# A change to a kernel

A Trainium2 kernel in Tile. Each change is traced through the code before it is run; then its result is given, and at the end why.

## The inputs

From the reference program:

~~~python
D_MODEL = 2048
BATCH = 1
SEQ = 256
DEPTH = 4
CHUNK = 64
N_MIXERS = 3
HEAD_DIM = 128
MIX_WIDTH = (3 * D_MODEL) // 4
MIX_HEADS = MIX_WIDTH // HEAD_DIM
MEM_WIDTH = D_MODEL // 4
MEM_HEADS = MEM_WIDTH // HEAD_DIM
BRANCH_WIDTH = MIX_WIDTH + MEM_WIDTH
N_MEM = 256
GMLP_GROUP = 128
Q_BLOCK = 128
DIFF_HEAD_DIM = HEAD_DIM // 2
REL_BUCKETS = 32
REL_MAX_DIST = 128
EPS = 1e-6
NEG = -1e30
A_IN = 2 * MIX_WIDTH + MEM_WIDTH + BRANCH_WIDTH
B_IN = 3 * MIX_WIDTH + MIX_HEADS + MEM_WIDTH + BRANCH_WIDTH
C_IN = 3 * MIX_WIDTH + MEM_WIDTH + BRANCH_WIDTH
N_A = (DEPTH + 2) // 3
N_B = (DEPTH + 1) // 3
N_C = DEPTH // 3
kernel_name = 'hybrid_gmlp_fox_diffattn_memory_trunk'
_drawn_inputs = setup_inputs
def setup_inputs(seed: int = 0) -> dict:
    key = jax.random.key(seed)
    it = iter(jax.random.split(key, 32))
    nrm = lambda shape, s: s * jax.random.normal(next(it), shape, jnp.float32)
    gain = lambda shape: 1.0 + 0.05 * jax.random.normal(next(it), shape, jnp.float32)
    din = D_MODEL ** -0.5
    return {
        'x': nrm((BATCH, SEQ, D_MODEL), 1.0),
        'mem': nrm((BATCH, N_MEM, D_MODEL), 1.0),
        'mem_norm_g': gain((D_MODEL,)),
        'rel_bias': nrm((REL_BUCKETS, MIX_HEADS), 0.5),
        'norm_g': gain((DEPTH, D_MODEL)),
        'w_mem_kv': nrm((DEPTH, D_MODEL, 2 * MEM_WIDTH), din),
        'mem_q_norm_g': gain((DEPTH, HEAD_DIM)),
        'mem_k_norm_g': gain((DEPTH, HEAD_DIM)),
        'w_out': nrm((DEPTH, BRANCH_WIDTH, D_MODEL), 0.5 * BRANCH_WIDTH ** -0.5),
        'a_w_in': nrm((N_A, D_MODEL, A_IN), din),
        'a_ln_g': gain((N_A, MIX_WIDTH)),
        'a_ln_b': nrm((N_A, MIX_WIDTH), 0.02),
        'a_w_s': nrm((N_A, MIX_HEADS, GMLP_GROUP, GMLP_GROUP), GMLP_GROUP ** -0.5),
        'a_b_s': 1.0 + nrm((N_A, MIX_HEADS, GMLP_GROUP), 0.1),
        'b_w_in': nrm((N_B, D_MODEL, B_IN), din),
        'b_b_f': jax.random.uniform(next(it), (N_B, MIX_HEADS), jnp.float32, 1.0, 4.0),
        'b_q_norm_g': gain((N_B, HEAD_DIM)),
        'b_k_norm_g': gain((N_B, HEAD_DIM)),
        'c_w_in': nrm((N_C, D_MODEL, C_IN), din),
        'c_q_norm_g': gain((N_C, DIFF_HEAD_DIM)),
        'c_k_norm_g': gain((N_C, DIFF_HEAD_DIM)),
        'c_lam': nrm((N_C, 4, DIFF_HEAD_DIM), 0.1),
        'c_subln_g': gain((N_C, 2 * DIFF_HEAD_DIM)),
    }
def setup_inputs(seed=0):
    import zlib
    import numpy as np
    out = dict(_drawn_inputs(seed))
    spreads = {}
    factors = {'mem_norm_g': 8.0,
     'mem_q_norm_g': 8.0,
     'mem_k_norm_g': 8.0,
     'a_ln_g': 5.528,
     'a_ln_b': 8.0,
     'b_b_f': 2.684,
     'b_q_norm_g': 8.0,
     'b_k_norm_g': 8.0,
     'c_q_norm_g': 7.012,
     'c_k_norm_g': 7.361,
     'c_subln_g': 8.0}
    for name, (base, spread) in spreads.items():
        noise = np.random.default_rng([zlib.crc32(name.encode()), seed]).standard_normal(out[name].shape)
        drawn = base * np.exp(spread * noise) if base else spread * noise
        out[name] = __import__('jax').numpy.asarray(drawn.astype(out[name].dtype))
    for name, factor in factors.items():
        out[name] = (out[name] * factor).astype(out[name].dtype)
    return out
~~~

## The kernel

This version passes the check below.

~~~python
import math
from contextlib import ExitStack
import concourse.bass as bass
import concourse.tile as tile
from concourse import mybir
from concourse._compat import with_exitstack
from concourse.masks import make_identity
F32 = mybir.dt.float32
F32R = mybir.dt.float32r
BF16 = mybir.dt.bfloat16
AF = mybir.ActivationFunctionType
ALU = mybir.AluOpType
AX = mybir.AxisListType
ET = mybir.EngineType
PSUM = bass.MemoryType.PSUM
DRAM = bass.MemoryType.DRAM
P = 128
D = 2048
S = 256
DEPTH = 4
KT = D // P
CW = 512
HD = 128
NH = 12
EPS = 1e-6
NEG = -1e30
BIG = 3.0e38
BIAS_PITCH = 512
RAW_BUFS = 4
PART_BUFS = 4
LAM_LAYER = 2
LAM_INIT = 0.8 - 0.6 * math.exp(-0.3 * LAM_LAYER)
G_MQ, G_MK, G_BQ, G_BK, G_CQ, G_CK, G_SUB = 0, 4, 8, 9, 10, 11, 12
@with_exitstack
def trunk_kernel(
    ctx: ExitStack,
    tc: tile.TileContext,
    x: bass.AP,
    x_t: bass.AP,
    mem: bass.AP,
    mem_t: bass.AP,
    gk_in: bass.AP,
    gains_in: bass.AP,
    bf_in: bass.AP,
    lam_in: bass.AP,
    bs_in: bass.AP,
    ln_in: bass.AP,
    ws_in: bass.AP,
    rel_in: bass.AP,
    onehot_in: bass.AP,
    w_kv: bass.AP,
    w_a: bass.AP,
    w_b: bass.AP,
    w_c: bass.AP,
    w_f: bass.AP,
    w_o: bass.AP,
    out: bass.AP,
):
    nc = tc.nc
    const = ctx.enter_context(tc.tile_pool(name="const", bufs=1))
    wpool = ctx.enter_context(tc.tile_pool(name="wpool", bufs=3))
    act = ctx.enter_context(tc.tile_pool(name="act", bufs=1))
    heads = ctx.enter_context(tc.tile_pool(name="heads", bufs=2))
    tmp = ctx.enter_context(tc.tile_pool(name="tmp", bufs=2))
    small = ctx.enter_context(tc.tile_pool(name="small", bufs=32))
    dram = ctx.enter_context(tc.tile_pool(name="dram", bufs=1, space=DRAM))
    ps_acc = ctx.enter_context(tc.tile_pool(name="ps_acc", bufs=4, space=PSUM))
    ps_s = ctx.enter_context(tc.tile_pool(name="ps_s", bufs=2, space=PSUM))
    ps_t = ctx.enter_context(tc.tile_pool(name="ps_t", bufs=2, space=PSUM))
    ctx.enter_context(tc.manual_schedule(engines={ET.PE, ET.Activation, ET.DVE}))
    def piece_sequence():
        seq = []
        for i in range(DEPTH):
            for n in (1, 0):
                seq.append((w_kv[i, n], range(8)))
        for i in range(DEPTH):
            src = (w_a[i // 3], w_b, w_c)[i % 3]
            for n in range(11 if i % 3 == 0 else 14):
                seq.append((src[n], range(8)))
            for n in range(4):
                seq.append((w_o[i, n], range(8) if n else (0, 1, 2, 3, 6, 7, 4, 5)))
        return [(src, kp) for src, order in seq for kp in order]
    pieces = piece_sequence()
    raws, parts = {}, {}
    state = {"slot": 0, "raw": 0, "part": 0}
    def load_until(n):
        while state["raw"] < min(n, len(pieces)):
            src, kp = pieces[state["raw"]]
            raw = wpool.tile([P, 1024], F32, tag="raw", name="raw", bufs=RAW_BUFS)
            nc.sync.dma_start(
                raw.rearrange("p (a b) -> p a b", a=2), src[:, 2 * kp : 2 * kp + 2, :]
            )
            raws[state["raw"]] = raw
            state["raw"] += 1
    def split_until(n):
        while state["part"] < min(n, len(pieces)):
            load_until(state["part"] + 1)
            raw = raws.pop(state["part"])
            hi = wpool.tile([P, 1024], F32R, tag="whi", name="whi", bufs=PART_BUFS)
            lo = wpool.tile([P, 1024], F32R, tag="wlo", name="wlo", bufs=PART_BUFS)
            nc.scalar.copy(hi, raw)
            nc.vector.tensor_sub(lo, raw, hi.bitcast(F32))
            parts[state["part"]] = (hi, lo)
            state["part"] += 1
    tasks, fresh, late = [], [], []
    def spawn(gen):
        if next(gen, tasks) is not tasks:
            fresh.append(gen)
    def tick():
        for gen in list(tasks):
            if next(gen, tasks) is tasks:
                tasks.remove(gen)
        tasks.extend(fresh)
        fresh.clear()
    def run_late():
        todo = list(late)
        late.clear()
        for fn in todo:
            fn()
    def between_slots():
        tick()
        split_until(state["slot"] + PART_BUFS)
        load_until(state["slot"] + PART_BUFS + RAW_BUFS)
        run_late()
    def chunk_product(parts_of):
        acc = [
            ps_acc.tile([P, CW], F32, tag="acc", name=f"acc{t}") for t in range(2)
        ]
        for n in range(8):
            between_slots()
            slot = state["slot"]
            kp = pieces[slot][1]
            guard = 0
            while parts_of(kp) is None:
                assert (tasks or fresh) and guard < 100
                tick()
                run_late()
                guard += 1
            xh, xl = parts_of(kp)
            hi, lo = parts.pop(slot)
            for kk in range(2):
                first = n == 0 and kk == 0
                last = n == 7 and kk == 1
                wh = hi[:, kk * CW : (kk + 1) * CW]
                wl = lo[:, kk * CW : (kk + 1) * CW]
                for t in range(2):
                    c = slice(kk * S + t * P, kk * S + (t + 1) * P)
                    nc.tensor.matmul(acc[t], xh[:, c], wh, start=first, stop=False)
                    nc.tensor.matmul(acc[t], xh[:, c], wl, start=False, stop=False)
                    nc.tensor.matmul(acc[t], xl[:, c], wh, start=False, stop=last)
            state["slot"] += 1
        return acc
    gk = const.tile([P, 5 * KT], F32, name="gk")
    nc.gpsimd.dma_start(gk, gk_in)
    def new_parts(kind, kp):
        hi = act.tile([P, 2 * S], F32R, tag=f"{kind}h{kp}", name=f"{kind}h{kp}")
        lo = act.tile([P, 2 * S], F32R, tag=f"{kind}l{kp}", name=f"{kind}l{kp}")
        return hi, lo
    def scaled_split(hi, lo, src, gcol):
        for kk in range(2):
            c = slice(kk * S, (kk + 1) * S)
            g = gk[:, gcol + kk : gcol + kk + 1]
            nc.scalar.activation(hi[:, c], src[:, c], AF.Copy, scale=g)
            nc.vector.scalar_tensor_tensor(
                lo[:, c], src[:, c], g, hi[:, c].bitcast(F32), ALU.mult, ALU.subtract
            )
    def transposed_piece(src, kind, gbase, kp, dst):
        raw = tmp.tile([P, 2 * S], F32, tag="sq", name="xraw", bufs=2)
        nc.sync.dma_start(
            raw.rearrange("p (a b) -> p a b", a=2), src[:, 2 * kp : 2 * kp + 2, :]
        )
        hi, lo = new_parts(kind, kp)
        scaled_split(hi, lo, raw, gbase + 2 * kp)
        dst[kp] = (hi, lo)
    def load_transposed(src, kind, gbase, dst):
        for kp in range(KT // 2):
            transposed_piece(src, kind, gbase, kp, dst)
            yield
    bparts, xparts = [None] * 8, [None] * 8
    transposed_piece(mem_t, "b", 4 * KT, 0, bparts)
    load_until(1)
    transposed_piece(mem_t, "b", 4 * KT, 1, bparts)
    split_until(1)
    ident = const.tile([P, P], F32, name="ident")
    make_identity(nc, ident)
    expo = const.tile([P, 16], F32, name="expo")
    nc.vector.memset(expo, -0.5)
    gains = const.tile([P, 13], F32, name="gains")
    nc.gpsimd.dma_start(gains, gains_in)
    def rsqrt_mean(dst, sums, n, width):
        nc.vector.tensor_scalar(dst, sums, 1.0 / width, EPS, ALU.mult, ALU.add)
        nc.gpsimd.tensor_tensor(dst, dst, expo[:, :n], ALU.pow)
    def finish_rms(ss, r):
        nc.vector.tensor_reduce(r, ss, AX.X, ALU.add)
        rsqrt_mean(r, r, 2, D)
    def token_rms(src, r):
        ss = small.tile([P, 2, 4], F32, tag="ss", name="ss", bufs=2)
        for n in range(5):
            if n > 0:
                for t in range(2):
                    nc.scalar.activation(
                        xo[t], xo[t], AF.Square, accum_out=ss[:, t, n - 1 : n]
                    )
            if n < 4:
                xo = []
                for t in range(2):
                    row = tmp.tile([P, CW], F32, tag="tb", name="xo", bufs=4)
                    nc.gpsimd.dma_start(
                        row, src[t * P : (t + 1) * P, n * CW : (n + 1) * CW]
                    )
                    xo.append(row)
                yield
        late.append(lambda: finish_rms(ss, r))
    def square_rows(src, rcols):
        sqs = []
        for t in range(2):
            sq = tmp.tile([P, CW], F32, tag="sq", name="sq", bufs=2)
            if rcols is None:
                nc.scalar.activation(sq, src[t], AF.Square)
            else:
                nc.scalar.activation(sq, src[t], AF.Square, scale=rcols[:, t : t + 1])
            sqs.append(sq)
        return sqs
    def norm_factors(sqs, rcols, width):
        n = CW // width
        sc = small.tile([P, 2, 8], F32, tag="sc2", name="sc", bufs=4)
        for t in range(2):
            nc.vector.tensor_reduce(
                sc[:, t, :n], sqs[t].rearrange("p (a b) -> p a b", a=n), AX.X, ALU.add
            )
        nc.vector.tensor_scalar(sc[:, :, :n], sc[:, :, :n], 1.0 / width, EPS, ALU.mult, ALU.add)
        nc.gpsimd.tensor_tensor(
            sc[:, :, :n], sc[:, :, :n], expo.rearrange("p (a b) -> p a b", a=2)[:, :, :n],
            ALU.pow,
        )
        if rcols is not None:
            for t in range(2):
                nc.gpsimd.tensor_tensor(
                    sc[:, t, :n], sc[:, t, :n], rcols[:, t : t + 1].to_broadcast([P, n]),
                    ALU.mult,
                )
        return [sc[:, t, :n] for t in range(2)]
    def times_cols(dst, src, cols, n):
        w = CW // n
        nc.vector.tensor_tensor(
            dst.rearrange("p (a b) -> p a b", a=n),
            src.rearrange("p (a b) -> p a b", a=n),
            cols.unsqueeze(2).to_broadcast([P, n, w]),
            ALU.mult,
        )
    def norm_task(acc, rcols, gain, width, dst, done=None):
        sqs = square_rows(acc, rcols)
        sc = []
        late.append(lambda: sc.extend(norm_factors(sqs, rcols, width)))
        yield
        yield
        qn = []
        for t in range(2):
            q = tmp.tile([P, CW], F32, tag="tb", name="qn", bufs=4)
            times_cols(q, acc[t], sc[t], CW // width)
            qn.append(q)
        for t in range(2):
            yield
            tb = ps_t.tile([P, 4, P], F32, tag="t", name="tb")
            for i in range(4):
                nc.tensor.transpose(tb[:, i, :], qn[t][:, i * P : (i + 1) * P], ident)
            nc.scalar.activation(dst[:, :, t * P : (t + 1) * P], tb, AF.Copy, scale=gain)
        if done:
            done()
    def scaled_rows(acc, rcols, dst):
        for t in range(2):
            nc.scalar.activation(dst[:, t, :], acc[t], AF.Copy, scale=rcols[:, t : t + 1])
    mk_d = [dram.tile([P, 4 * S], F32, name=f"mk_d{i}") for i in range(DEPTH)]
    mv_d = [dram.tile([P, 2 * CW], F32, name=f"mv_d{i}") for i in range(DEPTH)]
    r_mem = act.tile([P, 2], F32, tag="r", name="r_mem", bufs=3)
    r_x = act.tile([P, 2], F32, tag="r", name="r_x", bufs=3)
    def rest_of_mem():
        for kp in range(2, 8):
            transposed_piece(mem_t, "b", 4 * KT, kp, bparts)
            yield
    spawn(rest_of_mem())
    for i in range(DEPTH):
        acc = chunk_product(lambda kp: bparts[kp])
        vv = heads.tile([P, 2, CW], F32, tag="vv", name="mvv")
        def store_values(i=i, acc=acc, vv=vv):
            scaled_rows(acc, r_mem, vv)
            nc.gpsimd.dma_start(mv_d[i], vv.rearrange("p a b -> p (a b)"))
        if i == 0:
            def first_values():
                yield from token_rms(mem, r_mem)
                yield
                store_values()
            spawn(first_values())
        else:
            store_values()
        if i == 2:
            spawn(load_transposed(x_t, "x", 0, xparts))
        if i == 3:
            spawn(token_rms(x, r_x))
        acc = chunk_product(lambda kp: bparts[kp])
        kt = heads.tile([P, 4, S], F32, tag="kT", name="mkt")
        def store_keys(i=i, kt=kt):
            nc.gpsimd.dma_start(mk_d[i], kt.rearrange("p a b -> p (a b)"))
        spawn(norm_task(acc, r_mem, gains[:, G_MK + i : G_MK + i + 1], HD, kt, store_keys))
    ident_b = const.tile([P, P], BF16, name="ident_b")
    nc.vector.tensor_copy(ident_b, ident)
    causal = const.tile([P, P], BF16, name="causal")
    nc.gpsimd.memset(causal, 0.0)
    nc.gpsimd.affine_select(
        causal, causal, pattern=[[-1, P]], compare_op=ALU.is_ge, fill=NEG, base=0,
        channel_multiplier=1,
    )
    bf = const.tile([NH, 1], F32, name="bf")
    nc.gpsimd.dma_start(bf, bf_in)
    bs = const.tile([P, 2 * NH], F32, name="bs")
    nc.gpsimd.dma_start(bs, bs_in)
    qgains = const.tile([P, 13], F32, name="qgains")
    nc.vector.tensor_scalar_mul(qgains, gains, HD ** -0.5)
    nc.vector.tensor_scalar_mul(
        qgains[:, G_CQ : G_CQ + 1], gains[:, G_CQ : G_CQ + 1], (HD // 2) ** -0.5
    )
    subg = const.tile([P, 1], F32, name="subg")
    nc.vector.tensor_scalar_mul(subg, gains[:, G_SUB : G_SUB + 1], 1.0 - LAM_INIT)
    lam_row = const.tile([P, 4 * (HD // 2)], F32, name="lam_row")
    lam_d = lam_in[:, :]
    nc.gpsimd.dma_start(
        lam_row, bass.AP(tensor=lam_d.tensor, offset=lam_d.offset, ap=[[0, P], [1, 2 * HD]])
    )
    neg_lam = const.tile([P, 1], F32, name="neg_lam")
    rel = const.tile([32, NH], F32, name="rel")
    nc.gpsimd.dma_start(rel, rel_in)
    onehot = const.tile([32, 384], F32, name="onehot")
    nc.gpsimd.dma_start(onehot, onehot_in)
    bias_d = dram.tile([NH, P * (BIAS_PITCH + 1)], F32, name="bias_d")
    def diff_setup():
        ls = small.tile([P, 8], F32, tag="sc", name="lsum")
        pr = tmp.tile([P, CW], F32, tag="sq", name="pr", bufs=2)
        for m in range(2):
            nc.vector.tensor_mul(
                pr[:, :64], lam_row[:, m * 128 : m * 128 + 64],
                lam_row[:, m * 128 + 64 : m * 128 + 128],
            )
            nc.vector.tensor_reduce(ls[:, m : m + 1], pr[:, :64], AX.X, ALU.add)
        nc.scalar.activation(ls[:, 2:4], ls[:, :2], AF.Exp)
        nc.vector.tensor_sub(neg_lam, ls[:, 3:4], ls[:, 2:3])
        nc.vector.tensor_scalar(neg_lam, neg_lam, -LAM_INIT, None, ALU.add)
        pb = ps_s.tile([P, CW], F32, tag="s", name="pb")
        nc.tensor.matmul(pb[:NH, :384], rel, onehot, start=True, stop=True)
        wrow = tmp.tile([P, CW], F32, tag="sq", name="wrow", bufs=2)
        nc.vector.tensor_copy(wrow[:NH, :384], pb[:NH, :384])
        bd = bias_d[:, :]
        rows = bass.AP(
            tensor=bd.tensor, offset=bd.offset,
            ap=[[P * (BIAS_PITCH + 1), NH], [BIAS_PITCH + 1, P], [1, 384]],
        )
        nc.gpsimd.dma_start(rows, wrow[:NH, :384].unsqueeze(1).to_broadcast([NH, P, 384]))
    def bias_load(dst):
        bd = bias_d[:, :]
        src = bass.AP(
            tensor=bd.tensor, offset=bd.offset + P - 1,
            ap=[[BIAS_PITCH, P], [P * (BIAS_PITCH + 1), NH], [1, S]],
        )
        nc.gpsimd.dma_start(dst, src)
        nc.vector.memset(dst[:64, :, S - 64 :], NEG)
    def mem_scores(qt, mk, h, t):
        s = ps_s.tile([P, CW], F32, tag="s", name="s")
        nc.tensor.matmul(
            s[:, :S], qt[:, h, t * P : (t + 1) * P], mk[:, h * S : (h + 1) * S],
            start=True, stop=True,
        )
        st = small.tile([P, 8], F32, tag="sc", name="st")
        nc.vector.tensor_reduce(st[:, 0:1], s[:, :S], AX.X, ALU.max, negate=True)
        p = tmp.tile([P, S], F32, tag="p", name="p", bufs=4)
        late.append(
            lambda: nc.scalar.activation(
                p, s[:, :S], AF.Exp, bias=st[:, 0:1], accum_out=st[:, 1:2]
            )
        )
        return p, st, lambda: nc.vector.reciprocal(st[:, 2:3], st[:, 1:2])
    def fox_scores(qt, kt, h, hh, t, bias, cq):
        w = (t + 1) * P
        s = ps_s.tile([P, CW], F32, tag="s", name="s")
        nc.tensor.matmul(
            s[:, :w], qt[:, h, t * P : (t + 1) * P], kt[:, h, :w], start=True, stop=False
        )
        nc.tensor.matmul(s[:, t * P : w], ident_b, causal, start=False, stop=True)
        lg = tmp.tile([P, S], F32, tag="lg", name="lg")
        nc.vector.scalar_tensor_tensor(
            lg[:, :w], s[:, :w], cq[:, t, hh : hh + 1], bias[:, hh, :w],
            ALU.add, ALU.subtract,
        )
        st = small.tile([P, 8], F32, tag="sc", name="st")
        nc.vector.tensor_reduce(st[:, 0:1], lg[:, :w], AX.X, ALU.max, negate=True)
        p = tmp.tile([P, S], F32, tag="p", name="p", bufs=4)
        late.append(
            lambda: nc.scalar.activation(
                p[:, :w], lg[:, :w], AF.Exp, bias=st[:, 0:1], accum_out=st[:, 1:2]
            )
        )
        return p, st, lambda: nc.vector.reciprocal(st[:, 2:3], st[:, 1:2])
    def diff_scores(qt, kt, h, hh, t, bias):
        w = (t + 1) * P
        st = small.tile([P, 8], F32, tag="sc", name="st")
        ss = [ps_s.tile([P, CW], F32, tag="s", name=f"s{m}") for m in range(2)]
        for m in range(2):
            r = slice(64 * m, 64 * m + 64)
            nc.tensor.matmul(
                ss[m][:, :w], qt[r, h, t * P : (t + 1) * P], kt[r, h, :w],
                start=True, stop=True,
            )
        lgs = []
        for m in range(2):
            lg = tmp.tile([P, S], F32, tag="lg", name="lg")
            nc.vector.tensor_tensor_reduce(
                out=lg[:, :w], in0=ss[m][:, :w], in1=bias[:, hh, S - w :], scale=-1.0,
                scalar=BIG, op0=ALU.add, op1=ALU.min, accum_out=st[:, m : m + 1],
            )
            lgs.append(lg)
        ps = [tmp.tile([P, S], F32, tag="p", name="p", bufs=4) for m in range(2)]
        def exps():
            for m in range(2):
                nc.scalar.activation(
                    ps[m][:, :w], lgs[m][:, :w], AF.Exp, bias=st[:, m : m + 1], scale=-1.0,
                    accum_out=st[:, 2 + m : 3 + m],
                )
        def combine():
            nc.vector.reciprocal(st[:, 4:6], st[:, 2:4])
            nc.vector.tensor_mul(st[:, 5:6], st[:, 5:6], neg_lam)
            nc.vector.tensor_scalar(ps[1][:, :w], ps[1][:, :w], st[:, 5:6], None, ALU.mult)
            nc.vector.scalar_tensor_tensor(
                ps[0][:, :w], ps[0][:, :w], st[:, 4:5], ps[1][:, :w], ALU.mult, ALU.add
            )
        late.append(exps)
        return ps[0], st, combine
    def attention_task(scores, vv, finish, ready, diff=False, tiles=lambda t: t + 1):
        while not ready():
            yield
        units = [(t, h) for t in range(2) for h in range(4)]
        mo = [tmp.tile([P, CW], F32, tag="mo", name="mo", bufs=6) for t in range(2)]
        made, turned = {}, {}
        for n in range(len(units) + 3):
            if 0 <= n - 1 < len(units):
                made[n - 1][2]()
            tb = None
            if 0 <= n - 3 < len(units) or 0 <= n - 2 < len(units):
                tb = ps_t.tile([P, CW], F32, tag="t", name="tb")
            if 0 <= n - 3 < len(units):
                t, h = units[n - 3]
                pt, done_st = turned.pop(n - 3)
                f = slice(h * HD, (h + 1) * HD)
                av = tb[:, 2 * P : 2 * P + HD]
                for j in range(tiles(t)):
                    nc.tensor.matmul(
                        av, pt[:, j * P : (j + 1) * P], vv[:, j, f],
                        start=(j == 0), stop=(j == tiles(t) - 1),
                    )
            if 0 <= n - 2 < len(units):
                t, h = units[n - 2]
                p, st, _ = made.pop(n - 2)
                nk = tiles(t)
                for j in range(nk):
                    nc.tensor.transpose(
                        tb[:, j * P : (j + 1) * P], p[:, j * P : (j + 1) * P], ident
                    )
                pt = tmp.tile([P, S], F32, tag="pt", name="pt")
                nc.scalar.copy(pt[:, : nk * P], tb[:, : nk * P])
                turned[n - 2] = (pt, st)
            if n < len(units):
                made[n] = scores(*units[n])
            if 0 <= n - 3 < len(units):
                t, h = units[n - 3]
                f = slice(h * HD, (h + 1) * HD)
                if diff:
                    nc.vector.tensor_copy(mo[t][:, f], av)
                else:
                    nc.vector.tensor_scalar(mo[t][:, f], av, done_st[:, 2:3], None, ALU.mult)
            yield
            if diff and n < len(units):
                yield
        if diff:
            sqs = square_rows(mo, None)
            sc = []
            late.append(lambda: sc.extend(norm_factors(sqs, None, HD)))
            yield
            yield
            for t in range(2):
                times_cols(mo[t], mo[t], sc[t], 4)
        finish(mo)
    def gate_task(acc, rcols, mos, c, dst, pscale):
        sgs = []
        for t in range(2):
            sg = tmp.tile([P, CW], F32, tag="ta", name="sg", bufs=2)
            nc.scalar.activation(sg, acc[t], AF.Silu, scale=rcols[:, t : t + 1])
            sgs.append(sg)
        yield
        while mos[c] is None:
            yield
        br = []
        for t in range(2):
            b = tmp.tile([P, CW], F32, tag="tb", name="br", bufs=4)
            nc.vector.tensor_mul(b, mos[c][t], sgs[t])
            br.append(b)
        for j in range(2):
            yield
            kp = 2 * c + j
            tb = ps_t.tile([P, 4, P], F32, tag="t", name="tb")
            for kk in range(2):
                for t in range(2):
                    f = (2 * j + kk) * P
                    nc.tensor.transpose(tb[:, 2 * kk + t, :], br[t][:, f : f + P], ident)
            tbf = tb.rearrange("p a b -> p (a b)")
            hi, lo = new_parts("b", kp)
            if pscale is None:
                nc.scalar.copy(hi, tbf)
            else:
                nc.scalar.activation(hi, tbf, AF.Copy, scale=pscale)
            def rest(hi=hi, lo=lo, tbf=tbf):
                if pscale is None:
                    nc.vector.tensor_sub(lo, tbf, hi.bitcast(F32))
                else:
                    nc.vector.scalar_tensor_tensor(
                        lo, tbf, pscale, hi.bitcast(F32), ALU.mult, ALU.subtract
                    )
            late.append(rest)
            dst[kp] = (hi, lo)
    def gmlp_norm_task(vs, j, flag):
        lnp = []
        for c in range(3):
            for m in range(2):
                row = tmp.tile([P, CW], F32, tag="mo", name="lnp", bufs=6)
                src = ln_in[j, m : m + 1, c * CW : (c + 1) * CW]
                nc.gpsimd.dma_start(
                    row, bass.AP(tensor=src.tensor, offset=src.offset, ap=[[0, P], [1, CW]])
                )
                lnp.append(row)
        for t in range(2):
            stats = small.tile([P, 3, 6], F32, tag="bn", name="stats", bufs=2)
            for c in range(3):
                nc.vector.bn_stats(stats[:, c, :], vs[c][:, t, :])
            mv = small.tile([P, 8], F32, tag="sc", name="mv")
            nc.vector.bn_aggr(mv[:, 0:2], stats)
            nc.vector.tensor_scalar(mv[:, 1:2], mv[:, 1:2], EPS, None, ALU.add)
            nc.gpsimd.tensor_tensor(mv[:, 1:2], mv[:, 1:2], expo[:, :1], ALU.pow)
            for c in range(3):
                yield
                v = vs[c][:, t, :]
                nc.vector.tensor_scalar(
                    v, v, mv[:, 0:1], mv[:, 1:2], ALU.subtract, ALU.mult
                )
                nc.vector.tensor_mul(v, v, lnp[2 * c])
                nc.vector.tensor_add(v, v, lnp[2 * c + 1])
        flag.append(True)
    def gmlp_mix_task(acc, rcols, v, ws, c, j, mos, flag):
        us = []
        for t in range(2):
            u = tmp.tile([P, CW], F32, tag="ta", name="u", bufs=2)
            nc.scalar.activation(
                u, acc[t], AF.Gelu_apprx_tanh, scale=rcols[:, t : t + 1]
            )
            us.append(u)
        while not flag:
            yield
        yield
        res = []
        for t in range(2):
            sv = ps_s.tile([P, CW], F32, tag="s", name="sv")
            mo = tmp.tile([P, CW], F32, tag="mo", name="mo", bufs=6)
            for h in range(4):
                f = slice(h * HD, (h + 1) * HD)
                nc.tensor.matmul(
                    sv[:, f], ws[:, 4 * c + h, :], v[:, t, f], start=True, stop=True
                )
            def rest(mo=mo, sv=sv, u=us[t]):
                for h in range(4):
                    f = slice(h * HD, (h + 1) * HD)
                    b = NH * j + 4 * c + h
                    nc.vector.scalar_tensor_tensor(
                        mo[:, f], sv[:, f], bs[:, b : b + 1], u[:, f], ALU.add, ALU.mult
                    )
            late.append(rest)
            res.append(mo)
            yield
        mos[c] = res
    cum_d = dram.tile([NH, S], F32, name="cum_d")
    def forget_task(bias, cq, r, mos, flag):
        raw = tmp.tile([P, CW], F32, tag="ta", name="fraw", bufs=2)
        nf = KT * NH
        nc.gpsimd.dma_start(raw[:, :nf], w_f)
        fh = act.tile([P, nf], F32R, tag="fh", name="fh")
        fl = act.tile([P, nf], F32R, tag="fl", name="fl")
        nc.scalar.copy(fh, raw[:, :nf])
        nc.vector.tensor_sub(fl, raw[:, :nf], fh.bitcast(F32))
        yield
        yield
        while mos[3] is None:
            yield
        z = ps_s.tile([P, CW], F32, tag="s", name="z")
        for k in range(KT):
            a = xparts[k // 2][0][:, (k % 2) * S : (k % 2 + 1) * S]
            b = xparts[k // 2][1][:, (k % 2) * S : (k % 2 + 1) * S]
            wh = fh[:, k * NH : (k + 1) * NH]
            wl = fl[:, k * NH : (k + 1) * NH]
            nc.tensor.matmul(z[:NH, :S], wh, a, start=(k == 0), stop=False)
            nc.tensor.matmul(z[:NH, :S], wh, b, start=False, stop=False)
            nc.tensor.matmul(z[:NH, :S], wl, a, start=False, stop=(k == KT - 1))
            if k % 4 == 3:
                yield
        rt = ps_s.tile([P, CW], F32, tag="s", name="rt")
        for t in range(2):
            nc.tensor.matmul(
                rt[:NH, t * P : (t + 1) * P], r[:, t : t + 1].to_broadcast([P, NH]), ident,
                start=True, stop=True,
            )
        f = tmp.tile([P, CW], F32, tag="ta", name="f", bufs=2)
        e = tmp.tile([P, CW], F32, tag="ta", name="e", bufs=2)
        fz, fm = f[:NH, :S], f[:NH, S:]
        ea, ec = e[:NH, :S], e[:NH, S:]
        nc.vector.tensor_copy(ea, rt[:NH, :S])
        nc.vector.tensor_mul(fz, z[:NH, :S], ea)
        nc.vector.tensor_scalar(fz, fz, bf, None, ALU.add)
        yield
        nc.scalar.activation(ea, fz, AF.Abs)
        nc.scalar.activation(ea, ea, AF.Exp, scale=-1.0)
        nc.scalar.activation(ea, ea, AF.Ln, bias=1.0)
        yield
        nc.vector.tensor_scalar(fm, fz, 0.0, None, ALU.min)
        nc.vector.tensor_sub(fm, fm, ea)
        nc.vector.memset(fz, 1.0)
        nc.vector.tensor_tensor_scan(ec, fz, fm, 0.0, ALU.mult, ALU.add)
        nc.gpsimd.dma_start(cum_d, ec)
        cd = cum_d[:, :]
        nc.gpsimd.dma_start(
            bias, bass.AP(tensor=cd.tensor, offset=cd.offset, ap=[[0, P], [S, NH], [1, S]])
        )
        for _ in range(4):
            yield
        tb = ps_t.tile([P, 4, P], F32, tag="t", name="tb")
        for t in range(2):
            nc.tensor.transpose(
                tb[:, t, :NH], ec[:, t * P : (t + 1) * P], ident[:NH, :NH]
            )
        nc.vector.tensor_copy(cq, tb[:, :2, :NH])
        flag.append(True)
    x_d = [
        [[dram.tile([P, CW], F32, name=f"x_d{i}_{n}_{t}") for t in range(2)] for n in range(4)]
        for i in range(DEPTH - 1)
    ]
    def old_rows(i, n):
        res = []
        for t in range(2):
            rows, cols = slice(t * P, (t + 1) * P), slice(n * CW, (n + 1) * CW)
            xo = tmp.tile([P, CW], F32, tag="xo", name="xo", bufs=2)
            nc.gpsimd.dma_start(xo, x[rows, cols] if i == 0 else x_d[i - 1][n][t])
            res.append(xo)
        return res
    def residual_task(acc, i, n, xo, ss, r_next):
        last = i == DEPTH - 1
        xn = []
        for t in range(2):
            rows, cols = slice(t * P, (t + 1) * P), slice(n * CW, (n + 1) * CW)
            xt = tmp.tile([P, CW], F32, tag="tb", name="xn", bufs=4)
            nc.vector.tensor_add(xt, acc[t], xo[t])
            if last:
                nc.sync.dma_start(out[rows, cols], xt)
                continue
            nc.gpsimd.dma_start(x_d[i][n][t], xt)
            xn.append(xt)
        if last:
            return
        def squares():
            for t in range(2):
                sq = tmp.tile([P, CW], F32, tag="sq", name="sq", bufs=2)
                nc.scalar.activation(sq, xn[t], AF.Square, accum_out=ss[:, t, n : n + 1])
        late.append(squares)
        for jj in range(2):
            yield
            kp = 2 * n + jj
            tb = ps_t.tile([P, 4, P], F32, tag="t", name="tb")
            for kk in range(2):
                for t in range(2):
                    f = (2 * jj + kk) * P
                    nc.tensor.transpose(tb[:, 2 * kk + t, :], xn[t][:, f : f + P], ident)
            hi, lo = new_parts("x", kp)
            scaled_split(hi, lo, tb.rearrange("p a b -> p (a b)"), KT * (i + 1) + 2 * kp)
            xparts[kp] = (hi, lo)
        if n == 3:
            finish_rms(ss, r_next)
    for i in range(DEPTH):
        kind, j = i % 3, i // 3
        mk = act.tile([P, 4 * S], F32, tag="mk", name="mk")
        mv = act.tile([P, 2, CW], F32, tag="mv", name="mv")
        nc.gpsimd.dma_start(mk, mk_d[i])
        nc.gpsimd.dma_start(mv.rearrange("p a b -> p (a b)"), mv_d[i])
        mos = [None] * 4
        mixer_scale = subg if kind == 2 else None
        bnext = [None] * 8
        def product():
            return chunk_product(lambda kp: xparts[kp])
        def gate(c):
            acc = product()
            spawn(gate_task(acc, r_x, mos, c, bnext, mixer_scale if c < 3 else None))
        def memory():
            acc = product()
            qt = heads.tile([P, 4, S], F32, tag="qT", name="mqt")
            flag = []
            spawn(
                norm_task(
                    acc, r_x, qgains[:, G_MQ + i : G_MQ + i + 1], HD, qt,
                    lambda: flag.append(True),
                )
            )
            def finish(mo):
                mos[3] = mo
            spawn(
                attention_task(
                    lambda t, h: mem_scores(qt, mk, h, t), mv, finish, lambda: flag,
                    tiles=lambda t: 2,
                )
            )
        if kind == 0:
            ws = act.tile([P, NH, P], F32, tag="bias", name="ws")
            nc.gpsimd.dma_start(ws, ws_in[j])
            nc.vector.memset(ws[64:, :, :64], 0.0)
            vs, flag = [], []
            for c in range(3):
                acc = product()
                v = heads.tile([P, 2, CW], F32, tag=("kT", "kT", "vv")[c], name=f"v{c}")
                for t in range(2):
                    nc.scalar.activation(
                        v[:, t, :], acc[t], AF.Gelu_apprx_tanh, scale=r_x[:, t : t + 1]
                    )
                vs.append(v)
            spawn(gmlp_norm_task(vs, j, flag))
            memory()
            for c in range(3):
                acc = product()
                spawn(gmlp_mix_task(acc, r_x, vs[c], ws, c, j, mos, flag))
                if c == 2 and i == 0:
                    diff_setup()
                gate(c)
                if c == 1:
                    gate(3)
        else:
            memory()
            bias = act.tile([P, NH, S], F32, tag="bias", name="bias")
            fflag = []
            if kind == 1:
                cq = act.tile([P, 2, NH], F32, tag="cq", name="cq")
            else:
                bias_load(bias)
                fflag.append(True)
            width = HD if kind == 1 else HD // 2
            gq, gkc = (G_BQ, G_BK) if kind == 1 else (G_CQ, G_CK)
            for c in range(3):
                ready = []
                acc = product()
                qt = heads.tile([P, 4, S], F32, tag="qT", name="qt")
                spawn(norm_task(acc, r_x, qgains[:, gq : gq + 1], width, qt))
                acc = product()
                kt = heads.tile([P, 4, S], F32, tag="kT", name="kt")
                spawn(
                    norm_task(
                        acc, r_x, gains[:, gkc : gkc + 1], width, kt,
                        lambda ready=ready: ready.append(True),
                    )
                )
                if kind == 1 and c == 0:
                    spawn(forget_task(bias, cq, r_x, mos, fflag))
                acc = product()
                vv = heads.tile([P, 2, CW], F32, tag="vv", name="vv")
                scaled_rows(acc, r_x, vv)
                def finish(mo, c=c):
                    mos[c] = mo
                if kind == 1:
                    sc = lambda t, h, qt=qt, kt=kt, c=c: fox_scores(
                        qt, kt, h, 4 * c + h, t, bias, cq
                    )
                else:
                    sc = lambda t, h, qt=qt, kt=kt, c=c: diff_scores(
                        qt, kt, h, 4 * c + h, t, bias
                    )
                spawn(
                    attention_task(
                        sc, vv, finish, lambda ready=ready: ready and fflag,
                        diff=kind == 2,
                    )
                )
                if c == 1:
                    gate(3)
            for c in range(3):
                gate(c)
        r_next = act.tile([P, 2], F32, tag="r", name="r_x", bufs=3)
        ss = small.tile([P, 2, 4], F32, tag="ss", name="ss", bufs=2)
        for n in range(4):
            xo = old_rows(i, n)
            acc = chunk_product(lambda kp: bnext[kp])
            spawn(residual_task(acc, i, n, xo, ss, r_next))
        r_x = r_next
def _tiles(w, starts):
    import numpy as np
    res = np.empty((len(starts), P, KT, CW), w.dtype)
    for n, s in enumerate(starts):
        res[n] = w[:, s : s + CW].reshape(KT, P, CW).transpose(1, 0, 2)
    return res
def _by_partition(a):
    import numpy as np
    return np.ascontiguousarray(a.reshape(KT, P, -1).transpose(1, 0, 2))
def _onehot():
    import numpy as np
    limits = [1, 2, 3, 4, 5, 6, 7, 8, 12, 16, 23, 32, 46, 64, 91]
    res = np.zeros((32, 384), np.float32)
    for m in range(383):
        rel = m - 255
        b = sum(abs(rel) >= v for v in limits)
        res[b + (16 if rel > 0 else 0), m] = 1.0
    return res
def kernel(**inputs):
    import numpy as np
    import concourse.bacc as _bacc
    from concourse.bass_utils import run_bass_kernel_spmd as _run
    g = {k: np.asarray(v) for k, v in inputs.items()}
    x, mem = g["x"][0], g["mem"][0]
    mixw = NH * HD
    col = lambda a: a.reshape(-1, 1)
    twice = lambda a: np.concatenate([a, a])
    gains = [g["mem_q_norm_g"][i] for i in range(DEPTH)]
    gains += [g["mem_k_norm_g"][i] for i in range(DEPTH)]
    gains += [g["b_q_norm_g"][0], g["b_k_norm_g"][0]]
    gains += [twice(g["c_q_norm_g"][0]), twice(g["c_k_norm_g"][0]), g["c_subln_g"][0]]
    gk = [g["norm_g"][i] for i in range(DEPTH)] + [g["mem_norm_g"]]
    u, v, mq, gt = 0, mixw, 2 * mixw, 2 * mixw + CW
    order_a = [v, v + 512, v + 1024, mq, u, gt, u + 512, gt + 512, gt + 1536, u + 1024, gt + 1024]
    def order_qkv(mq):
        gt = mq + CW
        q, k, v = 0, mixw, 2 * mixw
        res = [mq, q, k, v, q + 512, k + 512, v + 512, gt + 1536, q + 1024, k + 1024, v + 1024]
        return res + [gt, gt + 512, gt + 1024]
    wf = g["b_w_in"][0][:, 3 * mixw : 3 * mixw + NH]
    feeds = [
        ("x", x),
        ("x_t", _by_partition(x.T)),
        ("mem", mem),
        ("mem_t", _by_partition(mem.T)),
        ("gk", np.concatenate([a.reshape(KT, P).T for a in gk], axis=1)),
        ("gains", np.stack(gains, axis=1)),
        ("b_f", col(g["b_b_f"][0])),
        ("lam", g["c_lam"][0]),
        ("b_s", g["a_b_s"].transpose(2, 0, 1).reshape(P, 2 * NH)),
        ("ln", np.stack([g["a_ln_g"], g["a_ln_b"]], axis=1)),
        ("w_s", g["a_w_s"].transpose(0, 3, 1, 2)),
        ("rel_bias", g["rel_bias"]),
        ("onehot", _onehot()),
        ("w_kv", np.stack([_tiles(g["w_mem_kv"][i], [0, CW]) for i in range(DEPTH)])),
        ("w_a", np.stack([_tiles(g["a_w_in"][j], order_a) for j in range(2)])),
        ("w_b", _tiles(g["b_w_in"][0], order_qkv(3 * mixw + NH))),
        ("w_c", _tiles(g["c_w_in"][0], order_qkv(3 * mixw))),
        ("w_f", _by_partition(wf).reshape(P, KT * NH)),
        ("w_o", np.stack([_tiles(g["w_out"][i], [n * CW for n in range(4)]) for i in range(DEPTH)])),
    ]
    nc = _bacc.Bacc("TRN2", target_bir_lowering=False, num_devices=1)
    arrays, args = {}, []
    for name, a in feeds:
        a = np.ascontiguousarray(a)
        arrays[f"in_{name}_dram"] = a
        args.append(
            nc.dram_tensor(
                f"in_{name}_dram", a.shape, mybir.dt.from_np(a.dtype), kind="ExternalInput"
            ).ap()
        )
    args.append(nc.dram_tensor("out_dram", (S, D), F32, kind="ExternalOutput").ap())
    with tile.TileContext(nc) as tc:
        trunk_kernel(tc, *args)
    r = _run(nc, [arrays], core_ids=[0])
    return r.results[0]["out_dram"].reshape(1, S, D)
~~~

## The check

Each version is built for the chip and then run in the instruction-level simulator with its race detector on. The run must end, and the outputs must be finite and agree with the reference within bounds. A version can fail by a data race, a semaphore race, a deadlock, NaN or inf, wrong values, a read of memory that it has not written, or a refusal by the build. The simulator fills memory that was never written with NaN and refuses most reads of bytes that still belong to an earlier tile. Tile gives a tile its slot at its first write; tiles of one tag take their slots in the order in which the code first writes them, while other ready work may be reordered; a deadlock over slots is found when the kernel is built.

## Change 1, to the kernel above

~~~diff
--- before.py
+++ after.py
@@ -67,7 +67,7 @@
     ps_acc = ctx.enter_context(tc.tile_pool(name="ps_acc", bufs=4, space=PSUM))
     ps_s = ctx.enter_context(tc.tile_pool(name="ps_s", bufs=2, space=PSUM))
     ps_t = ctx.enter_context(tc.tile_pool(name="ps_t", bufs=2, space=PSUM))
-    ctx.enter_context(tc.manual_schedule(engines={ET.PE, ET.Activation, ET.DVE}))
+    ctx.enter_context(tc.manual_schedule(engines={ET.PE, ET.Activation, ET.DVE, ET.Pool, ET.SP}))
     def piece_sequence():
         seq = []
         for i in range(DEPTH):
@@ -151,7 +151,6 @@
             state["slot"] += 1
         return acc
     gk = const.tile([P, 5 * KT], F32, name="gk")
-    nc.gpsimd.dma_start(gk, gk_in)
     def new_parts(kind, kp):
         hi = act.tile([P, 2 * S], F32R, tag=f"{kind}h{kp}", name=f"{kind}h{kp}")
         lo = act.tile([P, 2 * S], F32R, tag=f"{kind}l{kp}", name=f"{kind}l{kp}")
@@ -164,23 +163,34 @@
             nc.vector.scalar_tensor_tensor(
                 lo[:, c], src[:, c], g, hi[:, c].bitcast(F32), ALU.mult, ALU.subtract
             )
-    def transposed_piece(src, kind, gbase, kp, dst):
-        raw = tmp.tile([P, 2 * S], F32, tag="sq", name="xraw", bufs=2)
+    def transposed_load(src, kp):
+        raw = tmp.tile([P, 2 * S], F32, tag="xo", name="xraw", bufs=2)
         nc.sync.dma_start(
             raw.rearrange("p (a b) -> p a b", a=2), src[:, 2 * kp : 2 * kp + 2, :]
         )
+        return raw
+    def transposed_split(raw, kind, gbase, kp, dst):
         hi, lo = new_parts(kind, kp)
         scaled_split(hi, lo, raw, gbase + 2 * kp)
         dst[kp] = (hi, lo)
-    def load_transposed(src, kind, gbase, dst):
-        for kp in range(KT // 2):
-            transposed_piece(src, kind, gbase, kp, dst)
-            yield
+    def load_transposed(src, kind, gbase, dst, start=0):
+        raw = None
+        for kp in range(start, KT // 2 + 1):
+            if raw is not None:
+                transposed_split(raw, kind, gbase, kp - 1, dst)
+            if kp < KT // 2:
+                raw = transposed_load(src, kp)
+                yield
     bparts, xparts = [None] * 8, [None] * 8
-    transposed_piece(mem_t, "b", 4 * KT, 0, bparts)
-    load_until(1)
-    transposed_piece(mem_t, "b", 4 * KT, 1, bparts)
-    split_until(1)
+    early = 3
+    raw = transposed_load(mem_t, 0)
+    nc.sync.dma_start(gk, gk_in)
+    for kp in range(early):
+        load_until(kp + 1)
+        transposed_split(raw, "b", 4 * KT, kp, bparts)
+        if kp + 1 < early:
+            raw = transposed_load(mem_t, kp + 1)
+        split_until(kp + 1)
     ident = const.tile([P, P], F32, name="ident")
     make_identity(nc, ident)
     expo = const.tile([P, 16], F32, name="expo")
@@ -205,7 +215,7 @@
                 xo = []
                 for t in range(2):
                     row = tmp.tile([P, CW], F32, tag="tb", name="xo", bufs=4)
-                    nc.gpsimd.dma_start(
+                    nc.sync.dma_start(
                         row, src[t * P : (t + 1) * P, n * CW : (n + 1) * CW]
                     )
                     xo.append(row)
@@ -274,11 +284,7 @@
     mv_d = [dram.tile([P, 2 * CW], F32, name=f"mv_d{i}") for i in range(DEPTH)]
     r_mem = act.tile([P, 2], F32, tag="r", name="r_mem", bufs=3)
     r_x = act.tile([P, 2], F32, tag="r", name="r_x", bufs=3)
-    def rest_of_mem():
-        for kp in range(2, 8):
-            transposed_piece(mem_t, "b", 4 * KT, kp, bparts)
-            yield
-    spawn(rest_of_mem())
+    spawn(load_transposed(mem_t, "b", 4 * KT, bparts, early))
     for i in range(DEPTH):
         acc = chunk_product(lambda kp: bparts[kp])
         vv = heads.tile([P, 2, CW], F32, tag="vv", name="mvv")
~~~

### Trace

1. The hunks in order.
 - `manual_schedule` gains `ET.Pool` and `ET.SP`, so those two streams also keep the written order.
 - The Pool load of `gk` is removed from its old place.
 - `transposed_piece` becomes `transposed_load` (tag "xo", bufs 2, instead of "sq") plus `transposed_split`. `load_transposed` gains `start` and holds one raw across a yield.
 - The preamble makes pieces 0, 1, 2 with `early = 3`, loads `gk` on sync, and splits three weight pieces.
 - `token_rms` loads its "tb" rows on sync.
 - `rest_of_mem` is replaced by `load_transposed(..., early)`.

2. Ordering of Pool and SP. Question: can an in-order head wait for something written later? PE, Activation and DVE were already in written order. With all five fixed, a cycle needs a tile whose first write needs a slot whose last access is written later. Previously a blocked DMA could be passed on its own stream, so each DMA-written tag needs checking.

3. Tag "raw", 4 slots. At slot s, `split_until(s + 4)` consumes raws up to s+3, then `load_until(s + 8)` loads up to s+7. Raw s+7 reuses raw s+3, whose `scalar.copy` and `tensor_sub` are already written.
 - First trip: the preamble leaves `raw` = 3 and `part` = 3. Slot 0 loads and splits piece 3, then loads 4 to 7; piece 7 reuses piece 3.
 - Middle trip, s=100: piece 107 reuses 103, just split.
 - At the end `min(n, len(pieces))` stops both loops. SP never heads on a raw with a future release.

4. Tags "whi"/"wlo", 4 slots. The preamble holds parts 0 to 2, and slot 0 adds part 3. At s=1, part 4 reuses part 0, whose matmuls were written in slot 0. `parts.pop(slot)` finds each key. The preamble fits.

5. Tag "xo" in the preamble. Load(0) takes one slot. At kp=0, `load_until(1)`, split of raw0, load(1), `split_until(1)`. At kp=1, split of raw1, then load(2), which reuses raw0, already read by `scaled_split`. At kp=2 raw2 is split and no load follows. The spawned generator loads piece 3, reusing raw1, also read. Each load has its predecessor-but-one released by earlier lines.

6. The generator. `spawn` runs to the first yield with raw3 loaded. The tick in slot 0 splits 3 and loads 4; slot 1 splits 4 and loads 5; slot 4 splits 7 at kp=8 with no load, and ends. In `chunk_product`, slot n needs `bparts[n]`: 0, 1, 2 come from the preamble and 3 exists from slot 0. For x, start=0: spawned at i=2, load(0), then eight ticks of the next product split 0 to 7. `xparts` is first read in the later layer loop. Index `kp - 1` pairs with the raw loaded on the previous trip, so gains column `gbase + 2 * kp` matches the data.

7. "xo" shared with `old_rows`. Its first use is in layer 0 before the `w_o` products, long after x raw7 was split. Per n, two rows are loaded before the product and added in `residual_task` before its first yield, since `spawn` runs that part at once. The next two rows then find releases already written. Could the Pool head block later Pool work? It waits only on lines written earlier, so no.

8. `gk`. The DMA now follows load(0) on SP and precedes `transposed_split(raw, ..., 0, ...)`, the first reader. It is [128, 80] F32 to F32, no cast, no transpose, which the Trainium skill's DMA page permits on a Sync-issued DMA. Tile adds the completion wait for Activation and DVE readers.

9. "tb", 4 slots, in `token_rms`. Trip n squares the previous pair, then loads the next. Trips 0 and 1 fill four slots; trip 2 reuses pair 0, squared in trip 1; trip 3 reuses pair 1, squared in trip 2. The mem instance runs in the second product, before any `norm_task` exists. The x instance is spawned after the first product of i=3. The `norm_task` of i=2 has by then passed its four yields, with both transposes written. No pair is pinned by a later line, so SP cannot stall weight loads for ever. `finish_rms` is in `late`, run in the same `between_slots` as trip 4; `store_values` comes a tick later, so r_mem is written before it is read.

10. Pool arithmetic in order. `make_identity` and the `expo` memset precede every `ALU.pow` use. `norm_factors` writes reduce, scale, pow, multiply in sequence, and `times_cols` comes two yields later. Could a Pool DMA ahead of pow wait on something behind that pow? `mk_d[i]` waits for the final activation of `kt`, written before `done()`. `mv_d[i]` waits for `scaled_rows`, already written. The same Pool warning (cores are not ordered by consecutive instructions) is met by Tile's tracked dependencies.

11. "mo", 6 slots, is the tightest Pool-written tag: `gmlp_norm_task` DMAs six `lnp` tiles at once. In layer 0 nothing else has used it. The six tiles are last read by tick 6 of the memory product that follows; the attention task, spawned afterwards, writes its own "mo" tiles later. In layer 3 the slots last held layer 2's `mos`. All were multiplied in `gate_task` before the `bnext` parts could exist, and the `w_o` products guard on those parts. Closed.

12. "bias", "mk", "mv", one slot each.
 - Layer i's `mk`/`mv` loads follow the previous layer's `w_o` products, which need the gate of `mos[3]`, set in `finish` after all memory reads. `mk_d[0]` and `mv_d[0]` are stored long before.
 - `bias` in layer 1 follows every `ws` matmul. `bias_load` in layer 2 follows all `fox_scores`. `ws` in layer 3 follows all `diff_scores`. `bias_d` is written in layer 0 by `diff_setup`, before `bias_load`.

13. The forget path. `fraw` ("ta") is loaded and read at once; layer 0's `u` and `sg` tiles are already consumed. The Pool write of `cum_d` follows the scan, and the broadcast read follows the write with a tracked DRAM dependency, needed because the Trainium skill's DMA page says one queue does not order two DMAs. `cq` is copied before the flag.

14. "kT" reuse. `v0` and `v1` in layer 0 take the slots of mkt 2 and 3. `store_keys` for 3 is written within the first layer-0 product, ahead of `v0`. It sits on Pool behind the `mk`, `mv` and `ws` loads and constants, none of which waits for it. No cycle.

15. "sq" loses xraw; "xo" and "sq" both already existed as two 2 KiB slots, so space does not grow. Outer `raw`, `kp` and `early` are not captured: `load_until` and the lambdas bind their own names. No removed name (`transposed_piece`, `rest_of_mem`) is still called.

16. Weighing. Arithmetic is unchanged; load order, queue and tags move. The main risk is a deadlock from fixed Pool and SP order, and every DMA-written tag has its releases written before the reuse. The riskiest access is the six-tile `lnp` load, closed by the multiplies in `gate_task` preceding the `w_o` guard. How the builder treats Pool and SP inside `manual_schedule` is not printed. The forecast is a pass.

Verdict before the run: it passes the check (chance of passing: 90 in 100).

### Result

The version passed the check.

## Why change 1 passed

A near version deadlocked:

~~~text
DeadlockException: Deadlock detected!
Tile sq_1232 (needed by I-1233, InstActivation from kernel.py::231) is waiting for a slot of tag 'sq' (without tag= or offset=, a tile's tag is its name) of pool 'tmp' (bufs=2); all of that tag's slots are held by sq_1230, xraw_1209.
Tile raw_1246 (needed by I-1247, InstDMACopy from kernel.py::90) is waiting for a slot of tag 'raw' (without tag= or offset=, a tile's tag is its name) of pool 'wpool' (bufs=4); all of that tag's slots are held by raw_1137, raw_1163, raw_1189, raw_1215.
If the tiles on a line above must be live at the same time, raise bufs= for their tag or give some of them another tag.
[cut]
~~~

From that version to this one:

~~~diff
--- before.py
+++ after.py
@@ -165,5 +165,5 @@
             )
     def transposed_load(src, kp):
-        raw = tmp.tile([P, 2 * S], F32, tag="sq", name="xraw", bufs=2)
+        raw = tmp.tile([P, 2 * S], F32, tag="xo", name="xraw", bufs=2)
         nc.sync.dma_start(
             raw.rearrange("p (a b) -> p a b", a=2), src[:, 2 * kp : 2 * kp + 2, :]
~~~

`load_transposed` now holds `raw` across a `yield`, so any other tile of its tag written in that gap can block. The easiest place to break is the end of the second product of i=2. `spawn` puts the x loader in `fresh`, and `tick` runs `list(tasks)` before `tasks.extend(fresh)`, so the first tick only moves the loader. Ticks 2 to 8 split pieces 0 to 6 and load piece 7. Then `norm_task` is spawned and `square_rows` at once writes two "sq" tiles, while x piece 7 is split only in the next product's first tick.

With `tag="sq"`, the two slots hold that xraw and one sq. The second Square activation then waits for a slot whose release lies in later `scaled_split` lines, behind it in the fixed Activation order. The message shows this: sq_1232 waits on sq_1230 and xraw_1209. Its location as this product's end is likely, since it names tiles and not the loop trip. raw_1246 is likely a consequence: its four holders wait for copies behind the blocked activation.

`tag="xo"` prevents it. The other user, `old_rows`, first runs in layer 0, after piece 7 is split. The rule is the check's first-write slot rule plus the code's order. The kernel before the change split each piece before its yield.

On a chip. No chip run of this version is shown, and a pass in the simulator leaves that open.

The trace in hindsight. The forecast was right. Step 7 decides it for "xo", but no step asks what "sq" would have met, and the tick counts it leans on are off by one.
- Step 6, "The tick in slot 0 splits 3 and loads 4": that tick only moves the generator out of `fresh`; slot 1 splits 3 and loads 4, so piece 3 exists from slot 1 and not from slot 0, still before slot 3 needs it.
- Step 6, "slot 4 splits 7": slot 5 does.
- Step 6, "eight ticks of the next product split 0 to 7": they split 0 to 6; piece 7 waits for the first tick of i=3.
- Step 11, "last read by tick 6": six resumes fall in ticks 2 to 7, so tick 7.

The pass settles the build-time slot doubts for fixed Pool and SP order, which step 16 left open as unprinted builder behaviour.

To carry over. When a generator begins to hold a tile across a `yield` under fixed engine order, list every other writer of that tag that can run before the release. Count ticks from the scheduler code, including the one that only moves a new task into the list.
